# A change to a kernel

A Trainium2 kernel in raw Bass. Each change is traced through the code before it is run; then its result is given, and at the end why.

## The inputs

From the reference program:

~~~python
D_MODEL = 1024
BATCH = 1
SEQ = 128
DEPTH = 2
DEC_BATCH = 1
DEC_SEQ = 512
PAST_LEN = 128
GRID_W = 64
MIX_W = D_MODEL
N_HEADS = 4
QK_DIM = 64
V_DIM = 2 * QK_DIM
ATTN_W = N_HEADS * V_DIM
F_GROUPS = 4
F_CH = (MIX_W - ATTN_W) // F_GROUPS
FOURIER_W = F_GROUPS * F_CH
QK_W = N_HEADS * 2 * QK_DIM
IN_W = 2 * QK_W + ATTN_W + FOURIER_W
ROPE_THETA = 10000.0
Q_BLOCK = 128
D_FF = 2816
N_EXPERTS = 8
TOP_K = 2
D_FF_E = 1024
N_DENSE = (DEPTH + 1) // 2
N_MOE = DEPTH // 2
N_MOD = 6
EPS = 1e-6
kernel_name = "hybrid_diffattn_fnet_prefix_dit_step"
_drawn_inputs = setup_inputs
def setup_inputs(seed: int = 0) -> dict:
    key = jax.random.key(seed)
    ks = jax.random.split(key, 24)
    D = D_MODEL
    def nrm(k, shape, s):
        return jax.random.normal(k, shape, jnp.float32) * s
    return {
        "x_prompt": nrm(ks[0], (BATCH, SEQ, D), 1.0),
        "x_sample": nrm(ks[1], (DEC_BATCH, DEC_SEQ, D), 1.0),
        "cache_k": nrm(ks[2], (DEC_BATCH, DEPTH, PAST_LEN, N_HEADS, 2, QK_DIM), 1.0),
        "cache_v": nrm(ks[3], (DEC_BATCH, DEPTH, PAST_LEN, N_HEADS, V_DIM), 1.0),
        "c": nrm(ks[4], (DEC_BATCH, D), 1.0),
        "c_ctx": nrm(ks[5], (D,), 1.0),
        "g_attn_pre": 1.0 + nrm(ks[6], (DEPTH, D), 0.05),
        "g_attn_post": 1.0 + nrm(ks[7], (DEPTH, D), 0.05),
        "g_ffn_pre": 1.0 + nrm(ks[8], (DEPTH, D), 0.05),
        "g_ffn_post": 1.0 + nrm(ks[9], (DEPTH, D), 0.05),
        "w_ada": nrm(ks[10], (DEPTH, D, N_MOD * D), 0.5 * D ** -0.5),
        "b_ada": nrm(ks[11], (DEPTH, N_MOD * D), 0.01),
        "w_in": nrm(ks[12], (DEPTH, D, IN_W), D ** -0.5),
        "lam_params": nrm(ks[13], (DEPTH, 4, QK_DIM), 0.1),
        "g_subln": 1.0 + nrm(ks[14], (DEPTH, V_DIM), 0.05),
        "w_fnet": nrm(ks[15], (DEPTH, F_GROUPS, F_CH, F_CH), F_CH ** -0.5),
        "w_out": nrm(ks[16], (DEPTH, MIX_W, D), MIX_W ** -0.5),
        "w_gate": nrm(ks[17], (N_DENSE, D, D_FF), D ** -0.5),
        "w_up": nrm(ks[18], (N_DENSE, D, D_FF), D ** -0.5),
        "w_down": nrm(ks[19], (N_DENSE, D_FF, D), D_FF ** -0.5),
        "w_router": nrm(ks[20], (N_MOE, D, N_EXPERTS), D ** -0.5),
        "e_gate": nrm(ks[21], (N_MOE, N_EXPERTS, D, D_FF_E), D ** -0.5),
        "e_up": nrm(ks[22], (N_MOE, N_EXPERTS, D, D_FF_E), D ** -0.5),
        "e_down": nrm(ks[23], (N_MOE, N_EXPERTS, D_FF_E, D), D_FF_E ** -0.5),
    }
def setup_inputs(seed=0):
    import zlib
    import numpy as np
    out = dict(_drawn_inputs(seed))
    spreads = {}
    factors = {}
    for name, (base, spread) in spreads.items():
        noise = np.random.default_rng([zlib.crc32(name.encode()), seed]).standard_normal(out[name].shape)
        drawn = base * np.exp(spread * noise) if base else spread * noise
        out[name] = __import__('jax').numpy.asarray(drawn.astype(out[name].dtype))
    for name, factor in factors.items():
        out[name] = (out[name] * factor).astype(out[name].dtype)
    return out
~~~

## The kernel

This version passes the check below. Parts that the changes do not touch are left out, as marked.

~~~python
import itertools
import math
from contextlib import ExitStack
import numpy as np
import concourse.bass as bass
from concourse import mybir
from concourse.alu_op_type import AluOpType as ALU
F32 = mybir.dt.float32
F32R = mybir.dt.float32r
U32 = mybir.dt.uint32
I32 = mybir.dt.int32
ACT = mybir.ActivationFunctionType
AX = mybir.AxisListType
D = 1024
KC = D // 128
L = 2
T_LAT, T_CTX, PAST = 512, 128, 128
T = T_LAT + T_CTX
NT = T // 128
H, QK, V = 4, 64, 128
G = 4
F_DENSE, F_EXP, E = 2816, 1024, 8
UNIT = 2048
RING = 3
RAWS, SPLITS = 6, 3
FIRST = 8
COLS = UNIT // KC
# ... lines 28 to 30 left out
ROUNDS = -(-T // SLOTS)
COLS_T = 2 * (ROUNDS * E + 2)
EXP_UNITS = [("lower", 0), ("upper", 0), ("lower", 1), ("upper", 1), ("down", 0), ("lower", 2), ("upper", 2), ("down", 1),
             ("lower", 3), ("upper", 3), ("down", 2), ("down", 3)]
N_EU = len(EXP_UNITS)
# ... lines 36 to 41 stand in the diff
SH_A, SC_A, GT_A, SH_F, SC_F, GT_F = range(6)
V_BADA, V_GAPRE, V_GAPOST, V_GFPRE, V_GFPOST, V_C, V_CTX, V_SUB = 0, 48, 56, 64, 72, 80, 88, 96
def plan_units():
    units = [("ada", 0, u) for u in range(FIRST)]
    ada = [[("ada", 0, u) for u in range(8, 24)] + [("ada", 1, u) for u in range(8)],
           [("ada", 1, u) for u in range(8, 24)]]
    for l in range(L):
# ... lines 49 to 52 left out
        if l == 0:
            units += [("gate", l, 0), ("up", l, 0)]
            for b in range(1, N_BLK):
                units += [("gate", l, b), ("up", l, b), ("down", l, b - 1)]
# ... lines 57 to 60 left out
def stat_no(l, kind, t=0):
    if kind == "pre_a" and l == 0:
        return t + 1
    base = {"post_a": 5 + 20 * l, "pre_f": 5 + 20 * l, "post_f": 15 + 20 * l, "pre_a": 15}[kind]
    if kind == "post_f" and l == L - 1:
        return base + t + 1
    if kind[:4] == "post":
        return base + max(2 * t - 1, 0) + 1
    return base + min(2 * t + 2, 2 * NT - 1) + 1
def stat_col(l, kind, t=0):
    return l * 40 + {"pre_a": 0, "sub": 20, "post_a": 5, "pre_f": 10, "post_f": 15}[kind] + t
class Fills:
# ... lines 73 to 85 left out
    def next(self, key, b):
        before, k = self.total[b], self.per.get(b, 0) if self.i is not None else 0
# ... lines 88 to 90 left out
def build(nc, dram, out):
    units = plan_units()
    unit_no = {u: n for n, u in enumerate(units)}
    N_STATIC = unit_no["lower", 1, 0]
    split_no = list(itertools.accumulate((u[0] != "ada" for u in units), initial=0))
    with ExitStack() as ctx:
# ... lines 97 to 120 left out
        raw = [sb(f"raw{s}", [128, UNIT]) for s in range(RING)]
        wh = [sb(f"wh{s}", [128, UNIT], F32R) for s in range(RING)]
        wl = [sb(f"wl{s}", [128, UNIT], F32R) for s in range(RING)]
# ... lines 124 to 140 left out
        acc = at("acc", [128, NT, D], F32, m_off + 25600)
# ... lines 142 to 175 left out
        vcol = sb("vcol", [128, L, 128])
        modc = sb("modc", [128, L, 48, 2])
        mulc = sb("mulc", [128, 2 * L, KC, 2])
        arow = sb("arow", [128, COLS])
        ssq = sb("ssq", [128, L * 40])
        msq = sb("msq", [128, L * 40])
        rstd = sb("rstd", [128, L * 40])
        part = sb("part", [128, L, NT])
        mhalf = sb("mhalf", [128, 20])
# ... lines 185 to 195 left out
        gcol = sb("gcol", [128, KC, 2])
# ... lines 197 to 253 left out
        wh_ready, wl_ready = sem("wh_ready"), sem("wl_ready")
# ... lines 255 to 259 left out
        pool_const, pool_step = sem("pool_const"), sem("pool_step")
# ... lines 261 to 264 left out
        ssq_ready, rstd_ready = sem("ssq_ready"), sem("rstd_ready")
        z_ready = sem("z_ready")
        nrm_c_ready = sem("nrm_c_ready")
        nrm_v_ready, nrm_h_ready, hn_ready = sem("nrm_v_ready"), sem("nrm_h_ready"), sem("hn_ready")
# ... lines 269 to 278 left out
        half_ready = sem("half_ready")
        gcol_ready, gate_ready = sem("gcol_ready"), sem("gate_ready")
# ... lines 281 to 309 left out
        def _(pe):
# ... lines 311 to 347 left out
            def turn_norm(l, kind, product):
                all_read()
                m = 2 * l + (kind == "pre_f")
                def turn(c):
                    b = 4 + 2 * (c % 2)
                    fill(("turn", m, c), b)
                    for t in range(NT):
                        if c == 0:
                            pe.wait_ge(z_ready, NT * m + t + 1)
# ... lines 357 to 360 left out
                for c in range(KC):
                    if c + 2 < KC:
                        turn(c + 2)
                    pe.wait_ge(hn_ready, KC * m + c + 1)
# ... lines 365 to 367 left out
            def first_products(n, keys):
                def product(k):
                    if k == 0:
                        pe.wait_ge(wl_ready, split_no[n] + 1)
# ... lines 372 to 389 left out
            def proj_in(l):
                for u in range(1, 6):
                    n = unit_no["in", l, u]
                    pe.wait_ge(wl_ready, split_no[n] + 1)
# ... lines 394 to 406 left out
                for u in range(6, 8):
                    n = unit_no["in", l, u]
                    pe.wait_ge(wl_ready, split_no[n] + 1)
# ... lines 410 to 419 left out
            def attention(l):
# ... lines 421 to 423 left out
                steps = [(h, t) for h in range(H) for t in range(NT)]
                def scores(s):
# ... lines 426 to 435 left out
                    for cached in range(2):
                        keys = ((c_high, k_low, c_high), (kh, k_low, kh))[1 - cached]
                        n_k = PAST if cached else T_LAT
                        for i, (q, k) in enumerate(zip((qh, qh, q_low), keys)):
                            lo = T_LAT if cached and k is k_low else 0
# ... lines 441 to 447 left out
                def turn_probs(s):
                    no = 20 * l + s
# ... lines 450 to 465 left out
                for s in range(len(steps)):
# ... lines 467 to 472 left out
                    count = ADA_STEPS[l][s % NT]
# ... lines 474 to 542 left out
            def gate_rows(g):
                pe.wait_ge(gcol_ready, g + 1)
# ... lines 545 to 552 left out
            def proj_out(l):
                pe.wait_ge(mf_ready, 2 * G * (l + 1))
                for hf in range(2):
                    for kh in range(2):
                        n = unit_no["out", l, 2 * hf + kh]
                        pe.wait_ge(wl_ready, split_no[n] + 1)
# ... lines 559 to 574 left out
            def hidden(l, key, n0, i, slots, k):
                for part, name in enumerate(("gate", "up")):
                    if key[0] == "first" and part == 0:
                        continue
                    pe.wait_ge(wl_ready, split_no[n0] + part + 1 + i * k)
                    for j in range(2):
                        b = 2 * j
                        fill((key, name, j), b)
                        three([bank(b, 0, HALF), bank(b + 1, 0, HALF)],
                              lambda w, kk, j=j: w[:, kk * COLS + j * 128:kk * COLS + j * 128 + 128],
                              [(0, HALF), (HALF, T)], slots[part], range(KC)).then_inc(bank_full[b], 1)
            def down(l, key, n, i, slot, k):
                pe.wait_ge(wl_ready, split_no[n] + 1 + i * k)
# ... lines 588 to 625 left out
            def experts():
# ... lines 627 to 662 left out
                def turn(p, h, tiles, more=True):
                    for j, (kind, q) in enumerate(EXP_UNITS):
                        w_h, w_l = wh_x[j % SPLITS], wl_x[j % SPLITS]
                        pe.wait_ge(wl_ready, split_no[N_STATIC] + j + 1 + h * N_EU + p * (2 * N_EU))
# ... lines 667 to 754 left out
            for l in range(L):
# ... lines 756 to 761 left out
                first = first_products(unit_no["gate", 0, 0], [(("first", 0), "gate", j) for j in range(2)])
# ... lines 763 to 766 left out
        def full(eng, key, i=0, back=0):
            b, first, k = fills.named[key]
            first -= back * k
            eng.wait_ge(bank_full[b], first + i * k if k else first)
# ... lines 771 to 787 left out
        def free(ins, key):
            ins.then_inc(bank_free[fills.named[key][0]], 1)
        @block.sync
        def _(sp):
            sp.dma_start(consts[:, :], dram["consts"]).then_inc(params_landed, 16)
            sp.dma_start(vcol[:, :, :], dram["vcol"]).then_inc(params_landed, 16)
# ... lines 794 to 797 left out
            def unit(n, i=0, k=0, slot=None):
                s = n % RING
                if k:
                    sp.wait_ge(wl_ready, split_no[n - RING] + 1 + i * k)
                elif n >= RING and units[n - RING][0] == "ada":
                    multiplied(sp, n - RING)
                elif n >= RING:
                    sp.wait_ge(wl_ready, split_no[n - RING] + 1)
                src = dram["stream"][n] if not k else dram["stream"][bass.ds(n + i * k, 1)].rearrange("a p n -> p (a n)")
                sp.dma_start(raw[s][:, :], src).then_inc(raw_landed[s], 16)
            def first_expert(j):
                if j < RING:
                    sp.wait_ge(wl_ready, split_no[N_STATIC - RING + j] + 1)
# ... lines 811 to 818 left out
                else:
                    sp.wait_ge(wl_ready, split_no[N_STATIC] + j - RAWS + 1)
                sp.dma_start(raw_x[j % RAWS][:, :], dram["stream"][N_STATIC + j]).then_inc(landed_x[j % RAWS], 16)
            def expert(e, turn):
                for j in range(N_EU):
                    sp.wait_ge(wl_ready, split_no[N_STATIC] + j + 1 - RAWS + turn * N_EU)
# ... lines 825 to 831 left out
            for l in range(L):
                first = unit_no["in", l, 0]
# ... lines 834 to 852 left out
                body = unit_no["gate", l, 0] + 2 + RING
# ... lines 854 to 856 left out
                last = unit_no["down", l, N_BLK - 1]
# ... lines 858 to 884 left out
            sp.wait_ge(stored, 16 * (2 * L + NT))
        @block.gpsimd
        def _(pool):
            nc.gpsimd.memset(ones[:, :], 1.0).then_inc(pool_const, 1)
            nc.gpsimd.memset(mhalf[:, :], -0.5).then_inc(pool_const, 1)
            nc.gpsimd.memset(cond[:, :, :], 0.0).then_inc(pool_const, 1)
            pool.wait_ge(pool_const, 3)
            steps = [0]
            def split(n, i=0, k=0):
# ... lines 894 to 896 left out
                pool.wait_ge(wh_ready, split_no[n] + 1 + i * k)
                nc.gpsimd.tensor_tensor(wl[s][:, :], raw[s][:, :], wh[s][:, :].bitcast(F32), ALU.subtract).then_inc(wl_ready, 1)
            def sub_norm(l):
                for s in range(H * NT):
                    h, t = divmod(s, NT)
                    k, c = t * H + h, stat_col(l, "sub") + t * H + h
                    s0 = ssum[:, 0, t, h:h + 1]
                    pool.wait_ge(osq_ready, H * NT * l + s + 1)
                    nc.gpsimd.tensor_scalar(sfar[:, k:k + 1], s0, EPS, s0, ALU.mult, ALU.mult).then_inc(pool_step, 1)
                    pool.wait_ge(pool_step, steps[0] + 1)
                    nc.gpsimd.tensor_scalar(msq[:, c:c + 1], ssq[:, c:c + 1], 1.0 / V, sfar[:, k:k + 1], ALU.mult, ALU.add).then_inc(pool_step, 1)
                    pool.wait_ge(pool_step, steps[0] + 2)
                    nc.gpsimd.tensor_tensor(rstd[:, c:c + 1], msq[:, c:c + 1], mhalf[:, 0:1], ALU.pow).then_inc(pool_step, 1)
                    steps[0] += 3
# ... lines 911 to 944 stand in the diff
                                                 in_offset=bass.IndirectOffsetOnAxis(ap=rows[:, st:st + 1], axis=0)).then_inc(rows_here[to], 16)
            def write_lists():
                pool.wait_ge(list_clear, 16)
                pool.wait_ge(spot_ready, 1)
                for t in range(NT):
# ... lines 950 to 957 left out
            def add_rows(rows, nth):
                pool.wait_ge(yrow_ready, nth)
                pool.nop().then_inc(pool_mark, 1)
                for st in range(2):
                    nc.gpsimd.indirect_dma_start(out=sum_d, out_offset=bass.IndirectOffsetOnAxis(ap=rows[:, st:st + 1], axis=0),
                                                 in_=yrow[:, st, :], in_offset=None, compute_op=ALU.add).then_inc(added, 16)
# ... lines 964 to 979 left out
            def upto(n1):
                nonlocal n
                while n < n1:
                    split(n)
                    n += 1
# ... lines 985 to 1004 stand in the diff
                    pool.wait_ge(zero_ready, 1)
                    for t in range(NT + 2):
                        pool.dma_start(sum_d[t * 128:(t + 1) * 128, :], zero[:, :]).then_inc(added, 16)
                    for t in range(NT, NT + 2):
                        pool.dma_start(hn_d[t * 128:(t + 1) * 128, :], zero[:, :]).then_inc(zero_stored, 16)
                if l == 0:
                    last = unit_no["down", l, N_BLK - 1]
# ... lines 1012 to 1016 left out
                    upto(last + 2)
                else:
# ... lines 1019 to 1031 left out
                    pairs = pool.value_load(trips_i[0:1, 0:1], min_val=E // 2, max_val=ROUNDS * E // 2)
                    with pool.If(pairs > E // 2):
                        for h in range(2):
                            fetch_rows(h, rows_all[:, 2 * (E + h):2 * (E + h) + 2])
                        with pool.Fori(E // 2, pairs) as p:
# ... lines 1037 to 1047 stand in the diff
                s = n % RING
                if units[n][0] == "ada":
                    return
                act.wait_ge(raw_landed[s], 16 * (n // RING + 1) + i * (16 * (k // RING)))
                if not k and n >= RING:
                    multiplied(act, n - RING)
                nc.scalar.copy(wh[s][:, :], raw[s][:, :]).then_inc(wh_ready, 1)
            def square(l, kind, src, t, to):
                c = stat_col(l, kind, t)
                nc.scalar.activation(to[:, t, :], src[:, t, :], ACT.Square, accum_out=ssq[:, c:c + 1]).then_inc(ssq_ready, 1)
            def normalise(l, kind, t):
                act.wait_ge(rstd_ready, stat_no(l, kind, t))
                c = stat_col(l, kind, t)
                nc.scalar.activation(z[:, t, :], x[:, t, :], ACT.Copy, scale=rstd[:, c:c + 1]).then_inc(z_ready, 1)
            def mixed_square(l, hf, t):
                full(act, ("mix", l, hf, t))
                b = (5 * hf + t) % 8
                c = stat_col(l, "post_a", t)
                nc.scalar.activation(junk2[:, t, hf * 512:(hf + 1) * 512], bank(b, 0, 512), ACT.Square,
                                     accum_out=ssq[:, c:c + 1] if hf else part[:, l, t:t + 1]).then_inc(ssq_ready if hf else half_ready, 1)
            def mixed_norms(l):
                for t in range(NT + 1):
                    if t < NT:
                        mixed_square(l, 1, t)
                    if t:
                        act.wait_ge(x_ready, NT * 2 * l + t)
                        square(l, "pre_f", x, t - 1, junk2)
            def two_norms(first, second, to):
                r = 2 * first[0] + (first[1] == "post_f")
                for t in range(NT + 2):
                    if t < NT:
                        act.wait_ge(y_ready, t + 1)
                        square(*first, acc, t, to)
                    if t >= 2:
                        normalise(*second, t - 2)
                    if 1 <= t <= NT:
                        act.wait_ge(x_ready, NT * r + t)
                        square(*second, x, t - 1, to)
            def norm_high(l, kind):
                m = 2 * l + (kind == "pre_f")
                sh = SH_A if kind == "pre_a" else SH_F
                act.wait_ge(mul_ready, m + 1)
                for c in range(KC):
                    b = fills.named["turn", m, c][0]
                    full(act, ("turn", m, c))
                    if c >= 2:
                        act.wait_ge(hn_ready, KC * m + c - 1)
                    nc.scalar.activation(nrm_v[:, c % 2, 0:T_LAT], bank(b, 0, T_LAT), ACT.Identity,
                                         bias=modc[:, l, sh * KC + c, 0:1], scale=mulc[:, m, c, 0:1]).then_inc(nrm_v_ready, 1)
# ... lines 1097 to 1107 left out
            vc = vcol[:, 0, V_C:V_C + 16].rearrange("p (a c) -> p c a", a=2)
# ... lines 1109 to 1121 left out
            for l in range(L):
                n_in = unit_no["in", l, 0]
                norm_high(l, "pre_a")
                for u in range(6):
                    ahead(n_in + u)
                    for j in range(2):
                        c = 2 * u + j
                        if c < 4:
                            full(act, ("in", l, c))
                            nc.scalar.activation(qT[:, c, :].rearrange("p (a n) -> p a n", a=2), pair(2 * (c % 4)), ACT.Copy,
                                                 scale=-SCALE).then_inc(q_out, 1)
# ... lines 1133 to 1152 left out
                def o_square(s):
                    h, t = divmod(s, NT)
                    c = stat_col(l, "sub") + t * H + h
                    b, count, _ = fills.named["o", l, s]
                    act.wait_ge(bank_free[b], count)
                    if H * NT * l + s:
                        act.wait_ge(osq_ready, H * NT * l + s)
                    nc.scalar.activation(o_junk[:, :], o_all[:, t, h * V:(h + 1) * V], ACT.Square,
                                         accum_out=ssq[:, c:c + 1]).then_inc(osq_ready, 1)
# ... lines 1162 to 1239 left out
            def exp_split(j, p, h):
                act.wait_ge(landed_x[j % RAWS], landed_0[j % RAWS] + 16 * (j // RAWS + 1) + (h + p * 2) * (16 * N_EU // RAWS))
                nc.scalar.copy(wh_x[j % SPLITS][:, :], raw_x[j % RAWS][:, :]).then_inc(wh_ready, 1)
# ... lines 1243 to 1245 left out
            for t in range(NT):
                full(act, ("ht", t))
                b = fills.named["ht", t][0]
                nc.scalar.copy(hrow[:, t, :], ps[:, b * BANK:b * BANK + D]).then_inc(ht_ready, 1)
# ... lines 1250 to 1264 left out
            def turn(p, h, more=True, nxt=True):
# ... lines 1266 to 1300 left out
                for st in range(2):
                    for hf in range(2):
                        turned_by(act, (named(p), h, "y", st, hf), p)
                        nc.scalar.activation(yrow[:, st, hf * 512:(hf + 1) * 512], bank(4 + 2 * st + hf, 0, 512), ACT.Copy,
                                             scale=gslot[:, st:st + 1]).then_inc(yrow_ready, 1)
# ... lines 1306 to 1320 left out
            for t in range(NT):
                act.wait_ge(sum_here[t], 16)
                c = stat_col(1, "post_f", t)
                nc.scalar.activation(junk2[:, t, :], eacc[:, t, :], ACT.Square, accum_out=ssq[:, c:c + 1]).then_inc(ssq_ready, 1)
        @block.vector
        def _(dve):
            v = nc.vector
            chain = [0]
            def link(ins):
                chain[0] += 1
                ins.then_inc(dve_step, 1)
                dve.wait_ge(dve_step, chain[0])
# ... lines 1333 to 1336 left out
            def ada_col(l, u):
                full(dve, ("ada_col", l, u))
                b = fills.named["ada_col", l, u][0]
                free(v.tensor_tensor(modc[:, l, 2 * u:2 * u + 2, :], bank(b, BANK - 4, BANK).rearrange("p (j a) -> p j a", j=2),
                                     vcol[:, l, V_BADA + 2 * u:V_BADA + 2 * u + 2].unsqueeze(2).broadcast_to([128, 2, 2]),
                                     ALU.add), ("ada_col", l, u))
            def ada_done(l, u):
                b, count, _ = fills.named["ada_col", l, u]
                dve.wait_ge(bank_free[b], count)
# ... lines 1346 to 1360 stand in the diff
                    full(dve, ("turn", m, c))
                    if c >= 2:
                        dve.wait_ge(hn_ready, KC * m + c - 1)
                    b = fills.named["turn", m, c][0]
                    v.tensor_scalar(nrm_v[:, c % 2, T_LAT:T], bank(b + 1, 0, T_CTX), mulc[:, m, c, 1:2],
                                    modc[:, l, sh * KC + c, 1:2], ALU.mult, ALU.add).then_inc(nrm_c_ready, 1)
                context(0)
                for c in range(KC):
                    if c + 1 < KC:
# ... lines 1370 to 1377 stand in the diff
                        produce(t)
                    if t:
                        residual(l, kind, t - 1)
            def attention(l):
                col = None
# ... lines 1383 to 1387 left out
                def lowest(s, m):
                    full(dve, ("score", l, s, m))
                    if s % NT < 4:
                        ins = v.tensor_reduce(smn[:, m:m + 1], wide_bank(2 * m), AX.X, ALU.min)
                    else:
                        ins = v.tensor_reduce(smn[:, m:m + 1], bank(2 * m, 0, T_CTX), AX.X, ALU.min)
                    ins.then_inc(nmax_ready, 1)
                def difference(s):
                    h, t = divmod(s, NT)
                    w = T if t < 4 else T_CTX
                    for m in range(2):
                        b, count, _ = fills.named["score", l, s, m]
                        dve.wait_ge(bank_free[b], count)
                    link(v.reciprocal(rsum[:, :], ssum[:, 1, t, h:h + 1]))
                    link(v.tensor_scalar(coef[:, :], ssum[:, 0, t, h:h + 1], rsum[:, 0:1], nlam[:, l:l + 1], ALU.mult, ALU.mult))
                    p0, p1 = probs[:, s % 2, 0, 0:w], probs[:, s % 2, 1, 0:w]
                    v.scalar_tensor_tensor(out=p0, in0=p1, scalar=coef[:, 0:1], in1=p0, op0=ALU.mult, op1=ALU.add).then_inc(a_ready, 1)
                for s in range(H * NT):
                    lowest(s, 0)
                    lowest(s, 1)
                    if s == NT - 1:
                        halves = fT[:, :, 0:T_LAT].rearrange("p g (a n) -> p g a n", a=2)
                        v.tensor_tensor(fold[:, :, 0, :], halves[:, :, 0, :], halves[:, :, 1, :], ALU.add).then_inc(fold_ready, 1)
                        v.tensor_tensor(fold[:, :, 1, :], halves[:, :, 0, :], halves[:, :, 1, :], ALU.subtract).then_inc(fold_ready, 1)
# ... lines 1412 to 1431 left out
            def channel_transform(l):
                for i in range(2):
                    full(dve, ("m12", l, i))
                    b = (0, 7)[i]
                    v.tensor_scalar(m12[:, :, i, :], bank(b, 0, 512).rearrange("p (g e) -> p g e", g=G),
                                    1.0 if i == 0 else -1.0, None, ALU.mult).then_inc(m12_ready, 1)
                    dve.wait_ge(m12_ready, 2 * l + i + 1)
                    dve.nop().then_inc(bank_free[b], 1)
            def fourier(l):
                for g2 in range(2):
                    for t in range(NT):
                        r = NT * g2 + t
                        dve.wait_ge(zh_ready, 10 * l + r + 1)
                        v.tensor_tensor(z_l[:, t, 2 * g2:2 * g2 + 2, :], bank(2 + r % 6, 0, 512).rearrange("p (g e) -> p g e", g=2),
                                        z_h[:, t, 2 * g2:2 * g2 + 2, :].bitcast(F32), ALU.subtract).then_inc(zl_ready, 1)
# ... lines 1447 to 1450 left out
                for g in range(G):
                    dve.wait_ge(mf_h_ready, 5 * l + g + 1)
                    v.tensor_tensor(in_time(mx_l, g), bank(g, 0, T_LAT).rearrange("p (a n) -> p a n", a=2), in_time(mx_h, g).bitcast(F32), ALU.subtract).then_inc(mf_ready, 1)
# ... lines 1454 to 1456 left out
                v.tensor_tensor(mx_l[:, 4:8, T_LAT:T], bank(4, 0, 512).rearrange("p (g n) -> p g n", g=4),
                                mx_h[:, 4:8, T_LAT:T].bitcast(F32), ALU.subtract).then_inc(mf_ready, 4)
                dve.wait_ge(mf_ready, 2 * G * (l + 1))
                dve.nop().then_inc(bank_free[4], 1)
                def low(h):
                    dve.wait_ge(sub_h_ready, H * l + h + 1)
                    full(dve, ("sub", l, H - 1))
                    v.tensor_tensor(mx_l[:, h, :], sub_v[:, h % 2, :], mx_h[:, h, :].bitcast(F32), ALU.subtract).then_inc(mxa_ready, 1)
                for h in range(H):
# ... lines 1466 to 1469 left out
                    v.tensor_scalar(sub_v[:, h % 2, :], ps[:, b * BANK:b * BANK + T], gsub[:, l:l + 1], None, ALU.mult).then_inc(sub_v_ready, 1)
                    dve.wait_ge(sub_v_ready, H * l + h + 1)
                    dve.nop().then_inc(bank_free[b], 1)
                    if h:
                        low(h - 1)
                low(H - 1)
# ... lines 1476 to 1483 stand in the diff
                        full(dve, ("gate_bc", g, cond, hf))
                        v.tensor_copy(gate_bc[:, cond, hf * 512:(hf + 1) * 512], bank(4 + 2 * cond + hf, 0, 512)).then_inc(gate_ready, 1)
# ... lines 1486 to 1497 stand in the diff
                v.tensor_tensor(x[:, t, :], x[:, t, :], y[:, t, :], ALU.add).then_inc(x_ready, 1)
            def mixed_residual(l):
                def gated(hf, t):
                    if hf:
                        dve.wait_ge(ssq_ready, stat_no(l, "post_a", t))
                    else:
                        dve.wait_ge(half_ready, NT * l + t + 1)
                    b = (5 * hf + t) % 8
                    free(v.tensor_tensor(acc[:, t, hf * 512:(hf + 1) * 512], bank(b, 0, 512),
# ... lines 1507 to 1527 stand in the diff
                    view = sg[:, j, :].rearrange("p (a n) -> p a n", a=2)
                    v.tensor_tensor(view, view, pair(2 * j), ALU.mult).then_inc(hv_ready, 1)
                dve.wait_ge(hv_ready, 2 + (i * 2 + 2 if k else 0))
                dve.nop().then_inc(bank_free[0], 1)
                dve.nop().then_inc(bank_free[2], 1)
            def low_hidden(l, i, k):
                for j in range(2):
                    dve.wait_ge(hid_h_ready, j + 1 + (i * 2 + 2 if k else 0))
                    v.tensor_tensor(hid_l[:, j, :], sg[:, j, :], hid_h[:, j, :].bitcast(F32), ALU.subtract).then_inc(hid_ready, 1)
            def add_down(l, key, i, k, rs):
                for r in rs:
                    t, hf = divmod(r, 2)
                    full(dve, (key, "down", r), i)
                    a = acc[:, t, hf * 512:(hf + 1) * 512]
                    v.tensor_tensor(a, a, bank(4 + r % 4, 0, 512), ALU.add).then_inc(bank_free[4 + r % 4], 1)
            def route():
# ... lines 1544 to 1554 left out
                v.tensor_tensor(gdif[:, :], top8[:, :, 1], top8[:, :, 0], ALU.subtract).then_inc(gexp_ready, 1)
                io = iota8.unsqueeze(1).broadcast_to([128, NT, E])
                link(v.tensor_tensor(sel[:, :, :], io, idxf[:, :, 0:1].broadcast_to([128, NT, E]), ALU.is_equal))
                link(v.tensor_tensor(gsel[:, :, :], io, idxf[:, :, 1:2].broadcast_to([128, NT, E]), ALU.is_equal))
                link(v.tensor_tensor(both[:, :, :], sel[:, :, :], gsel[:, :, :], ALU.add))
                link(v.memset(csel[:, 0, :], 0.0))
                for t in range(1, NT):
                    link(v.tensor_tensor(csel[:, t, :], csel[:, t - 1, :], both[:, t - 1, :], ALU.add))
                v.tensor_tensor(tsel[:, :], csel[:, NT - 1, :], both[:, NT - 1, :], ALU.add).then_inc(sel_ready, 1)
# ... lines 1564 to 1569 left out
                link(v.tensor_scalar(slot_c[:, :], pos[:, :, 0], FAR, None, ALU.add))
                link(v.tensor_tensor(slot_c[:, :], slot_c[:, :], both[:, :, 0], ALU.mult))
                link(v.tensor_scalar(slot_c[:, :], slot_c[:, :], -FAR, None, ALU.add))
                for t in range(NT):
                    ins = v.tensor_scalar(pick[:, t, :], iota_s, slot_c[:, t:t + 1], None, ALU.is_equal)
                ins.then_inc(pick_ready, 1)
# ... lines 1576 to 1578 left out
                link(v.tensor_tensor(row_f[:, :], info[:, :, 1], spare_c, ALU.mult))
                link(v.tensor_tensor(row_f[:, :], spare_c, row_f[:, :], ALU.subtract))
                link(v.tensor_tensor(row_f[:, :], row_f[:, :], info[:, :, 0], ALU.add))
                v.tensor_copy(row_n[:, :], row_f[:, :]).then_inc(list_ready, 1)
            def counts():
                for r in range(ROUNDS):
                    link(v.tensor_scalar(left_f[:, r * E:(r + 1) * E], total[:, :], -float(r * SLOTS), None, ALU.add))
# ... lines 1586 to 1589 left out
                link(v.tensor_reduce(trips_f[:, 1:2], most[:, 1:ROUNDS], AX.X, ALU.add))
                link(v.tensor_scalar(trips_f[:, 1:2], trips_f[:, 1:2], 1.0, None, ALU.add))
                link(v.tensor_scalar(trips_f[:, 0:1], trips_f[:, 1:2], float(E // 2), None, ALU.mult))
# ... lines 1593 to 1612 left out
            def rows_low(key, to, j, p=0):
# ... lines 1614 to 1616 left out
                v.tensor_tensor(xg[to][:, 2 * j:2 * j + 2, 1, :], bank(b, 0, 2 * SLOTS).rearrange("p (c n) -> p c n", c=2),
                                xg[to][:, 2 * j:2 * j + 2, 0, :].bitcast(F32), ALU.subtract).then_inc(xl_ready, 1)
                dve.wait_ge(xl_ready, at)
                dve.nop().then_inc(bank_free[b], 1)
            def low(j, p=0, h=0):
                dve.wait_ge(wh_ready, split_no[N_STATIC] + j + 1 + h * N_EU + p * (2 * N_EU))
                v.tensor_tensor(wl_x[j % SPLITS][:, :], raw_x[j % RAWS][:, :], wh_x[j % SPLITS][:, :].bitcast(F32), ALU.subtract).then_inc(wl_ready, 1)
            def expert_turn(p, h, more=True, nxt=True):
                def product(q):
                    nth = q + 1 + h * EXP_BLK + p * (2 * EXP_BLK)
                    dve.wait_ge(esg_ready, nth)
                    v.tensor_tensor(esg[:, :, :], esg[:, :, :], gate_up(2 * (q % 2), 1), ALU.mult).then_inc(ehv_ready, 1)
# ... lines 1629 to 1631 left out
                def hidden_low(q):
                    nth = q + 1 + h * EXP_BLK + p * (2 * EXP_BLK)
                    dve.wait_ge(ehid_h_ready, nth)
                    v.tensor_tensor(ehid_l[:, :, :].rearrange("p a n -> p (a n)"), bank(2 * (q % 2), 0, 2 * SLOTS),
                                    ehid_h[:, :, :].rearrange("p a n -> p (a n)").bitcast(F32), ALU.subtract).then_inc(ehid_ready, 1)
# ... lines 1637 to 1691 left out
            v.tensor_tensor(lam2[:, :, :], lt[:, :, :, 0], lt[:, :, :, 1], ALU.mult).then_inc(lam_v, 1)
            dve.wait_ge(act_const, 2)
            v.tensor_tensor(dft_l[:, :], consts[:, 256:512], dft_h[:, :].bitcast(F32), ALU.subtract).then_inc(dft_ready, 1)
            v.tensor_tensor(rt_l[:, :, :], w_rt[:, :, :], rt_h[:, :, :].bitcast(F32), ALU.subtract).then_inc(dft_ready, 1)
# ... lines 1696 to 1707 left out
            for l in range(L):
# ... lines 1709 to 1720 left out
                def low_part(c):
# ... lines 1722 to 1724 left out
                    v.tensor_tensor((q_low if c % 2 == 0 else k_low)[:, c // 2, 0:T_LAT], a,
                                    (qh if c % 2 == 0 else kh)[:, c // 2, :].bitcast(F32), ALU.subtract).then_inc(qk_low, 1)
                dve.wait_ge(qk_cast, (2 * H + 1) * l + 1)
                v.tensor_tensor(k_low[:, :, T_LAT:T], kT[:, :, T_LAT:T], c_high[:, :, :].bitcast(F32), ALU.subtract).then_inc(qk_low, 1)
                for c in range(2 * H):
# ... lines 1730 to 1737 left out
                    v.tensor_tensor(a, a, rope_t[:, :], ALU.add).then_inc(rope_ready, 1)
# ... lines 1739 to 1817 left out
    A = np.asarray
# ... lines 1819 to 1830 left out
    for n, (kind, l, u) in enumerate(units):
# ... lines 1832 to 1844 left out
        elif kind in ("lower", "upper"):
# ... lines 1846 to 1881 left out
~~~

## The check

Each version is built for the chip and then run in the instruction-level simulator with its race detector on. The run must end, and the outputs must be finite and agree with the reference within bounds. A version can fail by a data race, a semaphore race, a deadlock, NaN or inf, wrong values, a read of memory that it has not written, or a refusal by the build. The simulator fills memory that was never written with NaN and refuses most reads of bytes that still belong to an earlier tile.

## Change 1, to the kernel above

~~~diff
--- before.py
+++ after.py
@@ -36,6 +36,7 @@
 EPS = 1e-6
 FAR = 1048576.0
 SCALE = QK ** -0.5
+ROOT_D = 32.0
 HALF = T // 2
 BANK = 512
 ADA_STEPS = ((1, 1, 1, 1, 2), (1, 1, 1, 1, 0))
@@ -911,34 +912,18 @@
                     pool.wait_ge(pool_step, steps[0])
                     nc.gpsimd.tensor_scalar(o_norm[:, t, h * V:(h + 1) * V], o_all[:, t, h * V:(h + 1) * V], rstd[:, c:c + 1], None,
                                             ALU.mult).then_inc(o_ready, 1)
-            def rsqrt(l, kind, width, no, count=1, eps=EPS):
-                c = stat_col(l, kind, no)
-                pool.wait_ge(ssq_ready, stat_no(l, kind, no))
-                nc.gpsimd.tensor_scalar(msq[:, c:c + count], ssq[:, c:c + count], 1.0 / width, eps, ALU.mult, ALU.add).then_inc(pool_step, 1)
-                steps[0] += 1
-                pool.wait_ge(pool_step, steps[0])
-                nc.gpsimd.tensor_tensor(rstd[:, c:c + count], msq[:, c:c + count], mhalf[:, 0:count], ALU.pow).then_inc(rstd_ready, 1)
-            def half_sums(l):
-                pool.wait_ge(half_ready, NT * (l + 1))
-                nc.gpsimd.tensor_scalar(part[:, l, :], part[:, l, :], 1.0 / D, EPS, ALU.mult, ALU.add).then_inc(pool_step, 1)
-                steps[0] += 1
-                pool.wait_ge(pool_step, steps[0])
-            def rsqrt_mixed(l, t):
-                c = stat_col(l, "post_a", t)
-                pool.wait_ge(ssq_ready, stat_no(l, "post_a", t))
-                nc.gpsimd.tensor_scalar(msq[:, c:c + 1], ssq[:, c:c + 1], 1.0 / D, part[:, l, t:t + 1], ALU.mult, ALU.add).then_inc(pool_step, 1)
-                steps[0] += 1
-                pool.wait_ge(pool_step, steps[0])
-                nc.gpsimd.tensor_tensor(rstd[:, c:c + 1], msq[:, c:c + 1], mhalf[:, 0:1], ALU.pow).then_inc(rstd_ready, 1)
-            def two_norms(first, second):
+            def root(l, kind, t):
+                c = stat_col(l, kind, t)
+                pool.wait_ge(ssq_ready, stat_no(l, kind, t))
+                add = part[:, l, t:t + 1] if kind == "post_a" else D * EPS
+                nc.gpsimd.scalar_tensor_tensor(out=rstd[:, c:c + 1], in0=ssq[:, c:c + 1], scalar=add, in1=mhalf[:, 0:1],
+                                               op0=ALU.add, op1=ALU.pow).then_inc(rstd_ready, 1)
+            def two_roots(first, second):
                 for t in range(NT + 1):
                     if t < NT:
-                        if first[1] == "post_a":
-                            rsqrt_mixed(first[0], t)
-                        else:
-                            rsqrt(*first, D, t)
+                        root(*first, t)
                     if t:
-                        rsqrt(*second, D, t - 1)
+                        root(*second, t - 1)
             def fetch_rows(to, rows):
                 for st in range(2):
                     nc.gpsimd.indirect_dma_start(out=xrow[to][:, st, :], out_offset=None, in_=hn_d,
@@ -985,20 +970,23 @@
             for l in range(L):
                 if l == 0:
                     for t in range(NT):
-                        rsqrt(0, "pre_a", D, t)
-                    n = FIRST + 2
-                    pool.wait_ge(wl_ready, 2)
-                if l:
-                    pool.wait_ge(hn_ready, KC * 2 * l + 3)
+                        root(0, "pre_a", t)
+                n = unit_no["in", l, 2]
+                pool.wait_ge(hn_ready, KC * (2 * l + 1))
+                pool.wait_ge(wl_ready, split_no[n])
                 upto(unit_no["in", l, 7] + 1)
                 sub_norm(l)
                 upto(unit_no["dft", l, 0] + 1)
                 upto(unit_no["gate", l, 0] + 1 if l == 0 else N_STATIC)
-                half_sums(l)
-                two_norms((l, "post_a"), (l, "pre_f"))
+                pool.wait_ge(half_ready, NT * (l + 1))
+                nc.gpsimd.tensor_scalar(part[:, l, :], part[:, l, :], 1.0, D * EPS, ALU.mult, ALU.add).then_inc(pool_step, 1)
+                steps[0] += 1
+                pool.wait_ge(pool_step, steps[0])
+                two_roots((l, "post_a"), (l, "pre_f"))
                 if l == 0:
-                    pool.wait_ge(hn_ready, KC + 3)
-                    upto(unit_no["gate", l, 0] + 2)
+                    n = unit_no["up", 0, 0] + 1
+                    pool.wait_ge(hn_ready, KC * 2)
+                    pool.wait_ge(wl_ready, split_no[n])
                     full(pool, ("turn", 1, KC - 1))
                     nc.gpsimd.memset(acc[:, :, :], 0.0).then_inc(acc_zero, 1)
                     nc.gpsimd.memset(zero[:, :], 0.0).then_inc(zero_ready, 1)
@@ -1037,11 +1025,11 @@
                             for h in range(2):
                                 more_turn(p, h)
                     pool.nop().then_inc(all_added, 1)
-                if l + 1 < L:
-                    two_norms((l, "post_f"), (l + 1, "pre_a"))
+                if l == 0:
+                    two_roots((0, "post_f"), (1, "pre_a"))
                 else:
                     for t in range(NT):
-                        rsqrt(l, "post_f", D, t)
+                        root(1, "post_f", t)
         @block.scalar
         def _(act):
             def split(n, i=0, k=0):
@@ -1346,15 +1334,24 @@
             def modulation(l, kind):
                 m = 2 * l + (kind == "pre_f")
                 sc, vg = (SC_A, V_GAPRE) if kind == "pre_a" else (SC_F, V_GFPRE)
-                link(v.tensor_scalar(mulc[:, m, :, :], modc[:, l, sc * KC:(sc + 1) * KC, :], 1.0, None, ALU.add))
+                link(v.tensor_scalar(mulc[:, m, :, :], modc[:, l, sc * KC:(sc + 1) * KC, :], 1.0, ROOT_D, ALU.add, ALU.mult))
                 v.tensor_tensor(mulc[:, m, :, :], mulc[:, m, :, :],
                                 vcol[:, l, vg:vg + KC].unsqueeze(2).broadcast_to([128, KC, 2]), ALU.mult).then_inc(mul_ready, 1)
             def low_unit(n):
                 s = n % RING
                 dve.wait_ge(wh_ready, split_no[n] + 1)
                 v.tensor_tensor(wl[s][:, :], raw[s][:, :], wh[s][:, :].bitcast(F32), ALU.subtract).then_inc(wl_ready, 1)
+            def low_piece(n, i):
+                s = n % RING
+                lo, hi = i * (UNIT // 4), (i + 1) * (UNIT // 4)
+                if i == 0:
+                    dve.wait_ge(wh_ready, split_no[n] + 1)
+                ins = v.tensor_tensor(wl[s][:, lo:hi], raw[s][:, lo:hi], wh[s][:, lo:hi].bitcast(F32), ALU.subtract)
+                if i == 3:
+                    ins.then_inc(wl_ready, 1)
             def norm_low(l, kind):
                 m = 2 * l + (kind == "pre_f")
+                following = {0: unit_no["in", 0, 1], 1: unit_no["up", 0, 0], 2: unit_no["in", 1, 1]}.get(m)
                 sh = SH_A if kind == "pre_a" else SH_F
                 dve.wait_ge(mul_ready, m + 1)
                 def context(c):
@@ -1370,8 +1367,8 @@
                         context(c + 1)
                     dve.wait_ge(nrm_h_ready, KC * m + c + 1)
                     v.tensor_tensor(hn_l[:, c, :], nrm_v[:, c % 2, :], hn_h[:, c, :].bitcast(F32), ALU.subtract).then_inc(hn_ready, 1)
-                    if m == 0 and c == 3:
-                        low_unit(FIRST + 1)
+                    if following and 2 <= c < 6:
+                        low_piece(following, c - 2)
             def tail(l, kind, produce):
                 for t in range(NT + 1):
                     if t < NT:
@@ -1476,8 +1473,9 @@
             def gate_column(g):
                 l, f = divmod(g, 2)
                 vec, gain = ((GT_A, V_GAPOST), (GT_F, V_GFPOST))[f]
-                v.tensor_tensor(gcol[:, :, :], modc[:, l, vec * KC:(vec + 1) * KC, :],
-                                vcol[:, l, gain:gain + KC].unsqueeze(2).broadcast_to([128, KC, 2]), ALU.mult).then_inc(gcol_ready, 1)
+                v.scalar_tensor_tensor(out=gcol[:, :, :], in0=modc[:, l, vec * KC:(vec + 1) * KC, :], scalar=ROOT_D,
+                                       in1=vcol[:, l, gain:gain + KC].unsqueeze(2).broadcast_to([128, KC, 2]),
+                                       op0=ALU.mult, op1=ALU.mult).then_inc(gcol_ready, 1)
             def gate_rows(g):
                 for cond in range(2):
                     for hf in range(2):
@@ -1486,12 +1484,14 @@
                 dve.wait_ge(gate_ready, 4 * (g + 1))
                 for b in range(4, 8):
                     dve.nop().then_inc(bank_free[b], 1)
+            def root(l, kind, t):
+                c = stat_col(l, kind, t)
+                dve.wait_ge(rstd_ready, stat_no(l, kind, t))
+                return rstd[:, c:c + 1]
             def residual(l, kind, t):
                 r = 2 * l + (kind == "post_f")
                 y = eacc if (l, kind) == (1, "post_f") else acc
-                dve.wait_ge(rstd_ready, stat_no(l, kind, t))
-                c = stat_col(l, kind, t)
-                link(v.scalar_tensor_tensor(out=y[:, t, :], in0=y[:, t, :], scalar=rstd[:, c:c + 1],
+                link(v.scalar_tensor_tensor(out=y[:, t, :], in0=y[:, t, :], scalar=root(l, kind, t),
                                             in1=gate_bc[:, 0 if t < 4 else 1, :], op0=ALU.mult, op1=ALU.mult))
                 if r == 3:
                     dve.wait_ge(sum_here[t], 16)
@@ -1507,21 +1507,17 @@
                                          gate_bc[:, 0 if t < 4 else 1, hf * 512:(hf + 1) * 512], ALU.mult), ("mix", l, hf, t))
                 for t in range(NT):
                     gated(0, t)
-                for t in range(NT + 2):
+                for t in range(NT + 1):
                     if t < NT:
                         gated(1, t)
-                    if t >= 2:
-                        c = stat_col(l, "pre_f", t - 2)
-                        dve.wait_ge(rstd_ready, stat_no(l, "pre_f", t - 2))
-                        v.tensor_scalar(z[:, t - 2, :], x[:, t - 2, :], rstd[:, c:c + 1], None, ALU.mult).then_inc(z_ready, 1)
-                    if t < NT:
+                        scale = root(l, "post_a", t)
                         for hf in range(2):
                             b, count, _ = fills.named["mix", l, hf, t]
                             dve.wait_ge(bank_free[b], count)
-                        c = stat_col(l, "post_a", t)
-                        dve.wait_ge(rstd_ready, stat_no(l, "post_a", t))
-                        v.scalar_tensor_tensor(out=x[:, t, :], in0=acc[:, t, :], scalar=rstd[:, c:c + 1], in1=x[:, t, :],
+                        v.scalar_tensor_tensor(out=x[:, t, :], in0=acc[:, t, :], scalar=scale, in1=x[:, t, :],
                                                op0=ALU.mult, op1=ALU.add).then_inc(x_ready, 1)
+                    if t:
+                        v.tensor_scalar(z[:, t - 1, :], x[:, t - 1, :], root(l, "pre_f", t - 1), None, ALU.mult).then_inc(z_ready, 1)
             def products(l, key, i, k):
                 for j in range(2):
                     full(dve, (key, "up", j), i)
~~~

### Trace

1. The diff in order.
- `ROOT_D = 32.0` is added.
- Pool: `rsqrt`, `half_sums`, `rsqrt_mixed` become `root`, one `scalar_tensor_tensor` from `ssq` to `rstd`. The `msq` step and its `pool_step` pair go.
- Pool layer start: `n = unit_no["in", l, 2]`, with waits on `hn_ready` and `wl_ready`. Inline `part` update. Before the zeroing, `n = up+1` with waits.
- Pool layer end: `two_roots` and `root(1, "post_f", t)`.
- DVE `modulation`: a factor `ROOT_D` in `mulc`.
- DVE `low_piece`: 512-column quarters of `wl[s]`, for in(0,1), up(0,0) and in(1,1), at c = 2..5.
- DVE `gate_column`: `ROOT_D` in `gcol`. A `root` helper in `residual`.
- DVE `mixed_residual`: z is produced one trip earlier, after x.

2. Scale. Before, rstd = (ssq/1024 + EPS)^-0.5. Now rstd = (ssq + 1024·EPS)^-0.5, which is the old value divided by 32. Does every reader get the 32 back? The readers are `normalise` and the z line (both lead through turns to `mulc`), `residual`, and the x update over `acc` that was multiplied by `gate_bc`. `mulc` = (mod+1)·32·gain, and the shift `modc` is added afterwards without the factor, which is right. `gcol` = mod·32·gain feeds `gate_bc` for g = 0..3, both `GT_A` and `GT_F`. The sub-norm keeps its own `1.0 / V`, `msq` and pow. Each path has exactly one factor.

3. Mixed sums. `part` holds the first half's squares and becomes part·1.0 + D·EPS. `root` for "post_a" adds `part[:, l, t:t+1]` to `ssq`, the second half, so EPS enters once. The other kinds add the immediate. `part` is complete by `pool.wait_ge(half_ready, NT * (l + 1))`, and its in-place write is waited through `pool_step` with `steps[0]` advanced by 1. No later `pool_step` count is off, since each removed increment went with its own `steps[0] += 1`.

4. Operands of the Pool instruction: `ssq`, `part`, `mhalf` and `rstd` are all SBUF fp32 [128,1]; none is PSUM. Pow was already run on Pool with `mhalf` as in1, and pointer scalars were already used there. Whether the builder takes `scalar_tensor_tensor` on Pool with a pow second op is not stated by the Trainium skill. It remains a small risk of refusal. On DVE, `in1` of `gate_column` is the same broadcast as before, and the instruction already appears in `difference`.

5. Count order in `two_roots`. For l=0: post0 6, post1 7, pre0 8, post2 9, pre1 10, up to post4 13, pre3 14, pre4 15. The loop emits post t, then pre t-1, giving that order.

6. `mixed_residual`: can z one trip earlier close a cycle?
- t=0: gated(1,0), `rstd_ready` ≥ 6, x0, `x_ready` 1.
- t=1: gated(1,1), ≥ 7, x1, then z0 waits for 8. ACT at t=1 does the mixed square of tile 1, waits `x_ready` ≥ 1 and squares x0, so `ssq_ready` reaches 8 and Pool gives 8. DVE had already issued gated(1,1), and nothing ACT needs lies behind z0.
- t=4: x4 after 13, z3 after 14; ACT's square of x3 needs `x_ready` 4, given at t=3.
- t=5: z4 waits for 15, from the square of x4, whose `x_ready` 5 is given. No cycle.
The same-engine read of x by z is ordered: rstd for pre_f t-1 depends on ACT's wait for `x_ready`. For the x update, `acc` still has both `bank_free` waits in front of it.

7. `wl_ready`, shared by Pool and DVE: can increments swap?
- m=0: in(0,1) was already split on DVE at c==3. Its increment now comes at c=5. Pool starts in(0,2) after `hn_ready` ≥ 8 and `wl_ready` ≥ `split_no[n]`. The old code had `n = FIRST + 2` and waited for 2, so the position agrees.
- m=1: Pool does `upto(gate+1)` before the roots. DVE reaches `norm_low` only after z, hence after rstd values produced behind that split. DVE's increment is for up, and Pool then waits for `split_no[up+1]`. Ordered.
- m=2: Pool runs `upto(last + 2)` before `two_roots((0,"post_f"),(1,"pre_a"))`, and DVE's last residual waits on those roots. `last + 2` leaves in(1,1) as the next unit if in(1,0) is `last + 1`. The unit list's lines for that are left out; the reset to in(1,2) has the same form as layer 0.
- m=3: `.get(m)` gives None, so no piece. The three unit numbers that `following` can take are nonzero, so `if following` is safe.

8. Pieces. 4·512 = 2048 = `UNIT`, for i = 0..3 at c = 2,3,4,5: full cover. Only the last carries an increment; is it enough for pieces 0..2? The DVE queue is strict FIFO, and by the Trainium skill's VectorE page the next op does not start until the pipe is empty. Each earlier piece also has a `hn_l` op with `hn_ready` behind it. The wait on `wh_ready` is at i=0. ACT's split waits `multiplied(act, n - RING)` before writing `wh[s]`, so PE has finished with the old `wl[s]` too. SP reloads raw only at `wl_ready` ≥ `split_no[n]+1`, after piece 3.

9. Deadlock through `wh_ready`. At c=2 DVE waits for ACT's split of up(0,0) or in(1,1). ACT in `norm_high` at c=4 waits for `hn_ready` KC·m+3, given by DVE at c=2 just before that piece. At c=5 it needs KC·m+4, which lies behind it. So if ACT splits the unit only after `norm_high`, the kernel hangs. The body of `ahead` and the ACT loop around out and down are left out. For layer 0, the old `low_unit(FIRST + 1)` at c==3 needed in(0,1) split before or early in `norm_high(0, "pre_a")`, while the loop's `ahead(n_in)` comes after it. That points to a lead of two units: `ahead(last)` then covers in(1,1), and `ahead` of the last out unit covers up(0,0) if gate follows directly. With `RING` 3, n+2 displaces n-1, already multiplied. The printed lines favour completion without proving it.

10. The later Pool waits. `hn_ready` ≥ 8(2l+1) is 8 and 24, and 16 for m=1, equal to the chunk totals DVE gives. Does anyone need Pool's next split before those? PE's `product` inside `turn_norm` waits only for n's own `wl_ready`: in(l,0) or gate(0,0), both split earlier. The `acc` memset comes later, but remains behind `full(pool, ("turn", 1, KC - 1))` and signals `acc_zero`; DVE's norm needs nothing from it. `n` stays bound in the enclosing function for `nonlocal n`.

11. Weighing. The algebra, statistic order, unit ownership and semaphore counts close. The riskiest new access is the DVE piece of `wl[s]` for up(0,0) and in(1,1), closed by the wait on `wh_ready`, behind which stands `multiplied(act, n - RING)`. What remains is ACT's unseen split position, and Pool's acceptance of the fused instruction. The forecast is a pass.

Verdict before the run: it passes the check (chance of passing: 80 in 100).

### Result

The version was refused by the build.

~~~text
ValueError: I-12594: Engine Pool is invalid for TensorScalarPtr instruction. Must be DVE. A scalar_tensor_tensor runs only on the Vector engine (DVE), and the compiler refuses the program. Use nc.vector.scalar_tensor_tensor
  line 1871, in kernel: build(nc, dram, out)
  line 887, in build: @block.gpsimd
  line 973, in _: root(0, "pre_a", t)
  line 919, in root: nc.gpsimd.scalar_tensor_tensor(out=rstd[:, c:c + 1], in0=ssq[:, c:c + 1], scalar=add, in1=mhalf[:, 0:1],
~~~

## Trying a fix

Step 4 of the trace already named this as a risk of refusal, and step 11 kept it. The build refuses I-12594, the `nc.gpsimd.scalar_tensor_tensor` in Pool's `root`, first reached by `root(0, "pre_a", t)`, because the instruction belongs to DVE. The repair needs two accepted Pool instructions with a counted `pool_step` wait between them.

~~~diff
--- before.py
+++ after.py
@@ -917,6 +917,8 @@
                 pool.wait_ge(ssq_ready, stat_no(l, kind, t))
                 add = part[:, l, t:t + 1] if kind == "post_a" else D * EPS
-                nc.gpsimd.scalar_tensor_tensor(out=rstd[:, c:c + 1], in0=ssq[:, c:c + 1], scalar=add, in1=mhalf[:, 0:1],
-                                               op0=ALU.add, op1=ALU.pow).then_inc(rstd_ready, 1)
+                nc.gpsimd.tensor_scalar(msq[:, c:c + 1], ssq[:, c:c + 1], 1.0, add, ALU.mult, ALU.add).then_inc(pool_step, 1)
+                steps[0] += 1
+                pool.wait_ge(pool_step, steps[0])
+                nc.gpsimd.tensor_tensor(rstd[:, c:c + 1], msq[:, c:c + 1], mhalf[:, 0:1], ALU.pow).then_inc(rstd_ready, 1)
             def two_roots(first, second):
                 for t in range(NT + 1):
~~~

Both replacement instructions have the forms that the passing kernel ran on Pool: a multiply and an add whose second scalar is an immediate or a `part` column, then a pow with `mhalf`. Each root adds one `pool_step` and one to `steps[0]`, so later counts agree, and `msq` has a column for each statistic. The scale stays reduced by 32, as the DVE factors need. The refusal hid everything after it; ACT's left-out split order for the quartered units is the main remaining risk. Chance of passing: 82 in 100.

The patched version passed the check.

The run confirms that the build takes both Pool instructions and that the factor of 32, the counts and the quartered splits hold in the simulator; the patched version was not run on a chip. The patch cures the fault. It gives up the single fused instruction in `root`, so the `msq` step and its wait return, while the rest of the change stays.

## Why change 1 failed

The rule is about the instruction kind on an engine, and the build's message is its source: a `scalar_tensor_tensor` is legal on the Vector engine alone, whatever its operands and operations. Before the change `rsqrt` and `rsqrt_mixed` kept to it with a `tensor_scalar`, a wait on `pool_step` and a `tensor_tensor`. The build refuses this version, so no program exists.

The trace in hindsight. Step 4 went wrong. It reached the deciding line, named engine legality as the question and closed it as "a small risk of refusal", on the ground that pow and pointer scalars already ran on Pool. Those are properties of an operation and an operand; the instruction kind was new to that engine. In the printed code before the change, Pool's compute instructions are `tensor_scalar`, `tensor_tensor` and `memset`, while each printed `scalar_tensor_tensor` stands on the vector engine: in `difference`, `residual` and `mixed_residual`.

Step 11 repeated the doubt and still forecast a pass. Step 8 leaned on too strong a rule: the Trainium skill's VectorE page says that the pipeline flush is not a data-visibility fence and that a next op that is not held starts earlier. That did not decide this result, and the patched version keeps the single increment on the last piece. Step 9 left the place of ACT's split open; the patched version keeps `low_piece` and its waits unchanged, so that order completes in the simulator. The arithmetic of steps 2 and 3 is in the patched version too and held.

To carry over. When a change gives an engine an instruction kind that it did not run before, as by fusing two Pool instructions into one, check that the kind is allowed on that engine; `scalar_tensor_tensor` is Vector only, even where its ALU operations and operand forms already run on Pool.
